# A change to a kernel

A Trainium2 kernel in Tile for eight cores. Each change is traced through the code before it is run; then its result is given, and at the end why.

## The inputs

From the reference program:

~~~python
D_MODEL = 2048
BATCH = 1
SEQ = 256
DEPTH = 1
GRID_W = 64
CTX_LEN = 256
HEAD_DIM = 128
MIX_WIDTH = D_MODEL
ATT_HEADS = MIX_WIDTH // 2 // HEAD_DIM
KV_HEADS = ATT_HEADS // 4
GROUP = ATT_HEADS // KV_HEADS
M_HEADS = (MIX_WIDTH - ATT_HEADS * HEAD_DIM) // HEAD_DIM
ATT_Q_W = ATT_HEADS * HEAD_DIM
KV_W = KV_HEADS * HEAD_DIM
M_W = M_HEADS * HEAD_DIM
N_GATES = 4 * M_HEADS
PROJ_WIDTH = ATT_Q_W + 2 * KV_W + 4 * M_W + N_GATES
SPLIT_POINTS = (ATT_Q_W, ATT_Q_W + KV_W, ATT_Q_W + 2 * KV_W, ATT_Q_W + 2 * KV_W + 2 * M_W,
                ATT_Q_W + 2 * KV_W + 3 * M_W, ATT_Q_W + 2 * KV_W + 4 * M_W)
AXIS_DIM = HEAD_DIM // 2
ROPE_THETA = 10000.0
Q_BLOCK = 128
MLSTM_CHUNK = 64
CONV_K = 5
D_FF = 256 * ((8 * D_MODEL // 3 + 255) // 256)
N_MOD = 9
RMS_EPS = 1e-6
kernel_name = 'hybrid_gqa_mlstm_macaron_dit_layer'
_drawn_inputs = setup_float32
def setup_float32(seed: int = 0) -> dict:
    key = jax.random.key(0)
    ks = jax.random.split(key, 20)
    D = D_MODEL
    nrm = lambda k, shape, scale: jax.random.normal(k, shape, jnp.float32) * scale
    f_bias = jnp.linspace(3.0, 6.0, M_HEADS, dtype=jnp.float32)
    gate_sel = jnp.array([0.0, 1.0, 0.0, 1.0], jnp.float32)
    gate_b = (nrm(ks[16], (DEPTH, 4, M_HEADS), 0.1)
              + gate_sel[None, :, None] * f_bias[None, None, :]).reshape(DEPTH, N_GATES)
    return {
        'x': nrm(ks[0], (BATCH, SEQ, D), 1.0),
        'c': nrm(ks[1], (BATCH, D), 1.0),
        'ctx': nrm(ks[2], (BATCH, CTX_LEN, D), 1.0),
        'c_ctx': nrm(ks[3], (D,), 1.0),
        'w_mod': nrm(ks[4], (DEPTH, D, N_MOD * D), 0.5 * D ** -0.5),
        'b_mod': nrm(ks[5], (DEPTH, N_MOD * D), 0.02),
        'g_norm': 1.0 + nrm(ks[6], (DEPTH, 3, D), 0.02),
        'w_ffn1_up': nrm(ks[7], (DEPTH, D, 2 * D_FF), D ** -0.5),
        'w_ffn1_down': nrm(ks[8], (DEPTH, D_FF, D), D_FF ** -0.5),
        'w_ffn2_up': nrm(ks[9], (DEPTH, D, 2 * D_FF), D ** -0.5),
        'w_ffn2_down': nrm(ks[10], (DEPTH, D_FF, D), D_FF ** -0.5),
        'w_in': nrm(ks[11], (DEPTH, D, PROJ_WIDTH), D ** -0.5),
        'q_gain': 1.0 + nrm(ks[12], (DEPTH, HEAD_DIM), 0.02),
        'k_gain': 1.0 + nrm(ks[13], (DEPTH, HEAD_DIM), 0.02),
        'conv_w': nrm(ks[14], (DEPTH, CONV_K, 2 * M_W), CONV_K ** -0.5),
        'conv_b': nrm(ks[15], (DEPTH, 2 * M_W), 0.02),
        'gate_b': gate_b,
        'm_gain': 1.0 + nrm(ks[17], (DEPTH, M_W), 0.02),
        'w_out': nrm(ks[18], (DEPTH, MIX_WIDTH, D), MIX_WIDTH ** -0.5),
        'g_final': 1.0 + nrm(ks[19], (D,), 0.02),
    }
def setup_float32(seed=0):
    import zlib
    import numpy as np
    out = dict(_drawn_inputs(seed))
    spreads = {}
    factors = {'b_mod': 3.204,
     'g_norm': 8.0,
     'q_gain': 8.0,
     'k_gain': 8.0,
     'conv_b': 64.0,
     'm_gain': 64.0,
     'g_final': 8.395,
     'conv_w': 4.446}
    for name, (base, spread) in spreads.items():
        noise = np.random.default_rng([zlib.crc32(name.encode()), seed]).standard_normal(out[name].shape)
        drawn = base * np.exp(spread * noise) if base else spread * noise
        out[name] = __import__('jax').numpy.asarray(drawn.astype(out[name].dtype))
    for name, factor in factors.items():
        out[name] = (out[name] * factor).astype(out[name].dtype)
    return out
def setup_inputs():
    return {k: jnp.asarray(v).astype(jnp.bfloat16) for k, v in setup_float32(0).items()}
~~~

## The kernel

This version passes the check below. Parts that the changes do not touch are left out, as marked.

~~~python
import math
import numpy as np
import ml_dtypes
import concourse.bass as bass
from concourse import mybir
F32 = mybir.dt.float32
BF = mybir.dt.bfloat16
ALU = mybir.AluOpType
ACT = mybir.ActivationFunctionType
AX = mybir.AxisListType
GROUPS = [list(range(8))]
D = 2048
KT = 16
FF = 704
EPS = 1e-6
HD = 128
LNSC = -0.5 * math.log(128.0)
# ... lines 18 to 49 left out
def kernel(tc, ins, outs):
# ... lines 51 to 58 left out
    with es:
        cp = es.enter_context(tc.sbuf_pool(name="const", bufs=1))
        wp = es.enter_context(tc.sbuf_pool(name="weights", bufs=1))
        xp = es.enter_context(tc.sbuf_pool(name="acts", bufs=1))
        sp = es.enter_context(tc.sbuf_pool(name="scratch", bufs=2))
        ps = es.enter_context(tc.psum_pool(name="ps", bufs=8))
        def bank(shape, dt=F32, name="bank"):
            return ps.tile(shape, dt, name=name, tag="b")
        def after(ins, earlier):
            tc.add_manual_dep(ins.ins, earlier.ins.name, mybir.DependencyInfo(mybir.DependencyClass.Sync, mybir.DependencyReason.DATA), reason="load pacing")
        held = []
# ... lines 70 to 81 left out
        def paced(t, src, depth=3):
            i = load(t, src)
            if len(flying) >= depth:
                after(i, flying[-depth])
            flying.append(i)
# ... lines 87 to 90 left out
        ident = cp.tile([128, 128], BF, name="ident")
# ... lines 92 to 97 left out
        for tt in range(2):
# ... lines 99 to 104 left out
        def load_wmod(ms, slot, ld=load):
            t = t16([128, KT, len(ms), 256], f"wmod{ms[0]}", slot)
            for i, m in enumerate(ms):
                for q in range(4):
                    ld(t[:, q * 4:(q + 1) * 4, i], wmv[:, q * 4:(q + 1) * 4, bass.ds(pid * 256 + m * D, 256)])
            return [t[:, :, i] for i in range(len(ms))]
# ... lines 111 to 131 left out
        for tt in range(2):
# ... lines 133 to 150 left out
        def rsqrt_act(dst, ssq, n, tag):
            p = dst.shape[0]
            nc.scalar.activation(dst, ssq, ACT.Ln, scale=1.0 / n, bias=epsc[0:p])
            nc.scalar.activation(dst, dst, ACT.Exp, scale=-0.5)
# ... lines 155 to 157 left out
        def evac(dst, src):
            evac_flip[0] ^= 1
            if evac_flip[0]:
                nc.scalar.activation(dst, src, ACT.Copy)
            else:
                nc.vector.tensor_copy(dst, src)
        E_ = mybir.EngineType
        region = [None]
        def fixed_order(*more):
            if region[0] is not None:
# ... lines 168 to 171 left out
        csf = cp.tile([128, KT, 2], F32, name="csf")
        nc.scalar.activation(csf[:].rearrange("p k v -> p v k"), craw[:], ACT.Silu)
        cs = cp.tile([128, KT, 2, 2], BF, name="cs")
        nc.vector.tensor_copy(cs[:, :, 0], csf[:])
        nc.vector.tensor_tensor(cs[:, :, 1], csf[:], cs[:, :, 0], op=ALU.subtract)
        pbm = bank([128, 64], BF, "pbm")
        bmT = cp.tile([128, 2, 9], F32, name="bmT")
        for j in range(2):
            nc.tensor.transpose(pbm[:, j * 16:j * 16 + 9], bm[:, j * 128:(j + 1) * 128], ident[0:9, 0:9])
        nc.vector.tensor_copy(bmT[:], pbm[:, 0:32].rearrange("p (j m) -> p j m", j=2)[:, :, 0:9])
        pgn = bank([128, 64], BF, "pgn")
        nc.tensor.transpose(pgn[:, 0:48], gn[:], ident[0:48, 0:48])
        gT = cp.tile([128, 3, 8, 2], F32, name="gT")
        nc.vector.tensor_copy(gT[:].rearrange("p i r j -> p (i r j)"), pgn[:, 0:48])
        def mods_matmul(wts, n, tag):
            pm = bank([128, n, 2, 2, 2], F32, "pm" + tag)
            def run(ms):
                for _ in one_by_one(ms):
                    pass
            def one_by_one(ms):
                for mi in ms:
                    for j in range(2):
                        for k in range(KT):
                            yield nc.tensor.matmul(pm[:, mi, j].rearrange("p a b -> p (a b)"), lhsT=wts[mi][:, k, j * 128:(j + 1) * 128],
                                             rhs=cs[:, k].rearrange("p a b -> p (a b)"), start=(k == 0), stop=(k == KT - 1))
            return pm, run, one_by_one
        def mods_mine(mine, pm, n, m0):
            for mi in range(n):
                nc.vector.tensor_tensor(mine[:, mi], pm[:, mi, :, 0],
                                        bmT[:, :, m0 + mi].unsqueeze(2).to_broadcast([128, 2, 2]), op=ALU.add)
            nc.vector.tensor_tensor(mine[:, 0:n], mine[:, 0:n], pm[:, :, :, 1], op=ALU.add)
# ... lines 203 to 208 left out
        def mods(wts, m0, tag):
            pm, run, _ = mods_matmul(wts, len(wts), tag)
            run(range(len(wts)))
            mine = cp.tile([128, len(wts), 2, 2], F32, name="mine" + tag)
            mods_mine(mine, pm, len(wts), m0)
            return mods_gather(mine, len(wts), tag)
        last_gain = [None]
        def gains_of(ev, ms, mg, i, vs, tag):
            res = {}
            for v in vs:
                G = cp.tile([128, 8, 2], F32, name=f"G{tag}{v}")
                nc.vector.scalar_tensor_tensor(G[:], in0=ev[:, :, mg, :, v], scalar=1.0, in1=gT[:, i], op0=ALU.add, op1=ALU.mult)
# ... lines 221 to 224 left out
        def gate_of(ev, m, v, half, tag):
            g = cp.tile([128, 8, 2], F32, name=f"gate{tag}{v}")
            nc.vector.tensor_scalar(g[:], ev[:, :, m, :, v], 0.5 if half else 1.0, None, op0=ALU.mult)
# ... lines 228 to 232 left out
        def token_norms(v):
            x = xt[v]
            ssq = sp.tile([128, 2], F32, name="ssqx", tag="ssqx")
            for tt in range(2):
                nc.scalar.activation(junk_x, x[:, tt], ACT.Square, accum_out=ssq[:, tt:tt + 1])
            r = sp.tile([128, 2], F32, name="rx", tag="rx")
            def scale():
                rsqrt_cols(r[:], ssq[:], D, "x")
                for tt in range(2):
                    nc.vector.tensor_scalar(x[:, tt], x[:, tt], r[:, tt:tt + 1], None, op0=ALU.mult)
            return scale
        def flip(v, q, tt):
            pt = bank([128, 8, 128], BF, "ptx")
            for kk in range(8):
                k = q * 8 + kk
                nc.tensor.transpose(pt[:, kk, :], xt[v][:, tt, k * 128:(k + 1) * 128], ident[:])
            evac(xn[q][:, :, v * 256 + tt * 128:v * 256 + (tt + 1) * 128], pt[:])
        def modulate(v, ks):
            G, S = gs1[v]
            for k in ks:
                h = xn[k // 8][:, k % 8, v * 256:(v + 1) * 256]
                nc.vector.tensor_scalar(h, h, G[:, k:k + 1], S[:, k:k + 1], op0=ALU.mult, op1=ALU.add)
        token_norms(0)()
        pmA, run_a, _ = mods_matmul(wmod0, 2, "A")
        run_a((0,))
        for q, tt in ((0, 0), (0, 1)):
# ... lines 259 to 261 left out
        mods_mine(mineA, pmA, 2, 0)
        for q, tt in ((1, 0), (1, 1)):
            flip(0, q, tt)
        scale_x1 = token_norms(1)
        warm0 = bank([128, 256], F32, "warm0")
        for _ in range(5):
# ... lines 268 to 273 left out
        for i in (1, 2):
            wu1.append(load_wu("w_ffn1_up", i, range(4), slot=1 + i))
        xown = cp.tile([64, D], BF, name="xown", tag="own")
# ... lines 277 to 279 left out
        small.append(lambda: load(sel[:], tabs["sel_b"][:, :]))
        ident_f = cp.tile([128, 128], F32, name="ident_f")
        small.append(lambda: load(ident_f[:], tabs["ident_f"][:, :]))
        masks = cp.tile([128, 2, 128], BF, name="masks")
        small.append(lambda: load(masks[:].rearrange("p a b -> p (a b)"), tabs["mask_b"][:, :]))
        edir = cp.tile([64, 2, 128], F32, name="edir")
        small.append(lambda: load(edir[:].rearrange("p a b -> p (a b)"), tabs["edir_f"][:, :]))
        rope = cp.tile([128, 2, 2, 128], F32, name="rope", tag="rope")
        small.append(lambda: load(rope[:].rearrange("p t a b -> p t (a b)"), tabs["rope_f"].rearrange("(t p) c -> p t c", p=128)))
        gains = cp.tile([128, 2, 128], BF, name="gains")
        small.append(lambda: load(gains[:, 0], ins["q_gain"][0].partition_broadcast(128)))
        small.append(lambda: load(gains[:, 1], ins["k_gain"][0].partition_broadcast(128)))
        gbr = cp.tile([128, 4], BF, name="gbr")
        for i, g in enumerate((1, 3, 0, 2)):
            small.append(lambda i=i, g=g: load(gbr[:, i:i + 1], ins["gate_b"][0, bass.ds(pid + g * 8, 1)].partition_broadcast(128)))
        cw = cp.tile([13, 128], BF, name="cw")
        small.append(lambda: load(cw[0:5, :], ins["conv_w"][0][:, bass.ds(pid * 128, 128)]))
        small.append(lambda: load(cw[5:10, :], ins["conv_w"][0][:, bass.ds(pid * 128 + 1024, 128)]))
        small.append(lambda: load(cw[10:12, :], ins["conv_b"][0].rearrange("(i c) -> i c", c=1024)[:, bass.ds(pid * 128, 128)]))
        small.append(lambda: load(cw[12:13, :], ins["m_gain"][0:1, bass.ds(pid * 128, 128)]))
        gfr = cp.tile([16, 128], BF, name="gfr")
        small.append(lambda: load(gfr[:], ins["g_final"].rearrange("(k p) -> k p", p=128)))
        wg32 = cp.tile([128, KT, 4, 8], BF, name="wg32")
        win = ins["w_in"][0].rearrange("(k p) c -> p k c", p=128)
        small.append(lambda: load(wg32[:].rearrange("p k g h -> p k (g h)"), win[:, :, 5632:5664]))
        wd1 = load_wd("w_ffn1_down", woven)
        wmod1 = load_wmod([2, 3], 0, woven)
        wmod1 += load_wmod([4], 1, paced)
        wi1 = t16([128, KT, 324], "wi1", 2)
        wi2 = t16([128, KT, 384], "wi2", 3)
        for t, c0, o, n in ((wi1, 132, pid * 64 + 1024, 64), (wi1, 196, pid * 128 + 3584, 128), (wi1, 0, pid * 128, 128),
                            (wi2, 256, pid * 128 + 2560, 128), (wi2, 128, pid * 128 + 1536, 128), (wi2, 0, pid * 128 + 4608, 128)):
            for q in range(4):
                paced(t[:, q * 4:(q + 1) * 4, c0:c0 + n], win[:, q * 4:(q + 1) * 4, bass.ds(o, n)])
        wmod2 = load_wmod([5, 6], 0, paced)
# ... lines 315 to 319 left out
        c40 = cp.tile([128, 1], F32, name="c40")
        nc.gpsimd.memset(c40[:], 40.0)
# ... lines 322 to 324 left out
        gfT = cp.tile([128, KT], F32, name="gfT")
        dg = cp.tile([128, 10, 128], BF, name="dg")
        ropeg = cp.tile([128, 2, 2, 2, 128], F32, name="ropeg")
        def mixer_constants():
# ... lines 329 to 331 left out
            pcw = bank([128, 64], BF, "pcw")
            nc.tensor.transpose(pcw[:, 0:13], cw[:], ident[0:13, 0:13])
            nc.tensor.transpose(pcw[:, 16:32], gfr[:], ident[0:16, 0:16])
            nc.vector.tensor_copy(cwT[:], pcw[:, 0:13])
            nc.vector.tensor_scalar(cb40[:], pcw[:, 10:12], 40.0, None, op0=ALU.add)
            nc.vector.tensor_copy(gfT[:], pcw[:, 16:32])
            for i in range(10):
                nc.vector.tensor_scalar(dg[:, i, :], ident[:], cwT[:, i:i + 1], None, op0=ALU.mult)
            for w in range(2):
                for tt in range(2):
                    nc.gpsimd.tensor_tensor(ropeg[:, w, tt, 0], rope[:, tt, 0], gains[:, w], op=ALU.mult)
                    gsw = gains[:, w].rearrange("p (a s d) -> p a s d", a=2, s=2)
                    for s in range(2):
                        nc.gpsimd.tensor_tensor(
                            ropeg[:, w, tt, 1].rearrange("p (a s d) -> p a s d", a=2, s=2)[:, :, s],
                            rope[:, tt, 1].rearrange("p (a s d) -> p a s d", a=2, s=2)[:, :, s],
                            gsw[:, :, 1 - s], op=ALU.mult)
        def ffn_up(act, wu, rhs, n, name, mid=None, rstd=None, first=0, hooks=None):
            for i, t in list(enumerate(wu))[first:]:
                wr = None
                if i == 2:
                    wr = xp.tile([128, KT, 2, 64], BF, name=name + "rem", tag="rem")
                    for q in range(4):
                        nc.gpsimd.tensor_copy(wr[:, q * 4:(q + 1) * 4], t[:, q * 4:(q + 1) * 4, :, 128:192])
                    if mid is not None:
                        mid()
                nb = 4 if i < 2 else 3
                banks = [bank([128, n], F32, "pu") for _ in range(nb)]
                cuts = [slice(0, 256), slice(256, 512)] if hooks and i == 0 else [slice(0, n)]
                for c in cuts:
                    for k in range(KT):
                        if k == 4 and i == 0 and mid is not None and rstd is not None:
# ... lines 364 to 366 left out
                        for b in range(nb):
                            w = t[:, k, b % 2, (b // 2) * 128:(b // 2 + 1) * 128] if b < 2 or i < 2 else wr[:, k].rearrange("p h c -> p (h c)")
                            nc.tensor.matmul(banks[b][:, c], lhsT=w, rhs=rhs(k)[:, c], start=(k == 0), stop=(k == KT - 1), skip_group_check=len(cuts) > 1)
                for f in range(2):
# ... lines 371 to 373 left out
                    s = sp.tile([128, 512], F32, name="silu_s", tag="silu_s", bufs=2)
                    if rstd is None:
                        nc.scalar.activation(s[0:m, 0:n], pa[0:m, :], ACT.Silu)
                        nc.vector.tensor_tensor(act[0:m, i * 2 + f, :], s[0:m, 0:n], pb, op=ALU.mult)
                        continue
                    w = n - 1
                    sh = sp.tile([128, 2], F32, name="shift", tag="shift")
                    nc.vector.tensor_copy(sh[0:m, 0:1], pa[0:m, w:n])
                    nc.vector.tensor_tensor(s[0:m, 0:w], pa[0:m, 0:w], rstd[0:m], op=ALU.mult)
                    nc.scalar.activation(s[0:m, 0:w], s[0:m, 0:w], ACT.Silu, bias=sh[0:m, 0:1])
                    nc.vector.tensor_copy(sh[0:m, 1:2], pb[:, w:n])
                    u = s[:, w:2 * w]
                    nc.vector.tensor_tensor(u[0:m], pb[:, 0:w], rstd[0:m] if m == 128 else rstd[64:128], op=ALU.mult)
                    nc.vector.scalar_tensor_tensor(act[0:m, i * 2 + f, :], in0=u[0:m], scalar=sh[0:m, 1:2], in1=s[0:m, 0:w], op0=ALU.add, op1=ALU.mult)
# ... lines 388 to 392 left out
        def down_block(part, c, tt, kl):
            b = bank([128, 512], F32, "pd")
            for j, (l, r) in enumerate(kl):
                nc.tensor.matmul(b[:], lhsT=l, rhs=r[:, c * 512:(c + 1) * 512], start=(j == 0), stop=(j == len(kl) - 1))
            evac(part[:, tt], b[:])
        def new_part():
            return sp.tile([128, 2, 512], BF, name="part", tag="part", bufs=4)
# ... lines 400 to 418 left out
        class Own:
            def __init__(self, recv, gate, prev, G, tag, xtag, raw=False):
                self.recv, self.gate, self.prev, self.G, self.tag = recv, gate, prev, G, tag
                self.x = cp.tile([128, KT, 32], F32, name="x" + tag, tag=xtag)
                self.xg = sp.tile([128, KT, 32], BF if raw else F32, name="xg" + tag, tag="hown" if raw else "xg", bufs=1)
                self.sq = sp.tile([128, KT, 32], BF, name="sq" + tag, tag="sq")
            def block(self, c, eng=nc.gpsimd):
                ks = slice(c * 4, c * 4 + 4)
                sm = bank([128, 4, 32], F32, "psum_" + self.tag)
# ... lines 428 to 432 left out
                nc.vector.tensor_tensor(x, sm[:], bc(self.gate[:, ks], 4), op=ALU.mult)
                nc.vector.tensor_tensor(x, x, self.prev[:, ks], op=ALU.add)
                nc.scalar.activation(self.sq[:, ks], x, ACT.Square)
                return eng.tensor_tensor(self.xg[:, ks], x, bc(self.G[:, ks], 4), op=ALU.mult)
            def rstd(self):
                p = bank([128, 32], F32, "pssq")
                for k in range(KT):
                    nc.tensor.matmul(p[:], lhsT=ones_b[:, 0:128], rhs=self.sq[:, k, :], start=(k == 0), stop=(k == KT - 1))
                r = sp.tile([128, 32], F32, name="r" + self.tag, tag="r32")
                rsqrt_act(r[:], p[:], D, self.tag)
                return r
            def half(self, q, r, S, h, eng=nc.vector):
                ks = slice(q * 8, (q + 1) * 8)
                g = self.xg[:, ks]
                eng.tensor_tensor(g, g, r[:].unsqueeze(1).to_broadcast([128, 8, 32]), op=ALU.mult)
                return eng.tensor_tensor(h[:, ks], g, bc(S[:, ks], 8), op=ALU.add)
            def new_h(self):
                return sp.tile([128, KT, 32], BF, name="h" + self.tag, tag="hown", bufs=1)
# ... lines 451 to 454 left out
        pt = bank([128, KT, 64], BF, "pxo")
        for k in range(KT):
            nc.tensor.transpose(pt[:, k, :], xown[:, k * 128:(k + 1) * 128], ident[0:64, 0:64])
        xT = cp.tile([128, KT, 64], BF, name="xT")
# ... lines 459 to 461 left out
        kT = cp.tile([128, 512], BF, name="kT")
# ... lines 463 to 465 left out
        qT = cp.tile([128, 256], BF, name="qT")
# ... lines 467 to 469 left out
        def head_rstd(srcs):
            ssq = sp.tile([128, 2], F32, name="hssq", tag="hssq")
            junk = sp.tile([128, 128], BF, name="hjunk", tag="hjunk")
            n = len(srcs)
            for i, src in enumerate(srcs):
                nc.scalar.activation(junk[:], src, ACT.Square, accum_out=ssq[:, i:i + 1])
            rsqrt_act(ssq[:, 0:n], ssq[:, 0:n], HD, "h")
            return ssq
        def roped(dst, src, r, which, tt):
            t1 = sp.tile([128, 128], F32, name="ro1", tag="ro1")
            t2 = sp.tile([128, 128], F32, name="ro2", tag="ro2")
            nc.vector.scalar_tensor_tensor(t1[:], in0=src, scalar=r, in1=ropeg[:, which, tt, 0], op0=ALU.mult, op1=ALU.mult)
            for s in range(2):
                nc.vector.scalar_tensor_tensor(v4(t2[:])[:, :, s], in0=v4(src)[:, :, 1 - s], scalar=r,
                                               in1=v4(ropeg[:, which, tt, 1])[:, :, s], op0=ALU.mult, op1=ALU.mult)
            nc.gpsimd.tensor_tensor(dst, t1[:], t2[:], op=ALU.add)
        def roped_raw(dst, src, which, tt):
            t1 = sp.tile([128, 128], F32, name="ro1", tag="ro1")
            t2 = sp.tile([128, 128], F32, name="ro2", tag="ro2")
            nc.vector.tensor_tensor(t1[:], src, ropeg[:, which, tt, 0], op=ALU.mult)
            for s in range(2):
                nc.vector.tensor_tensor(v4(t2[:])[:, :, s], v4(src)[:, :, 1 - s], v4(ropeg[:, which, tt, 1])[:, :, s], op=ALU.mult)
            nc.gpsimd.tensor_tensor(dst, t1[:], t2[:], op=ALU.add)
        def conv_in(h, cols, at={}, extra=None):
            pm = bank([128, 256], F32, "pmk")
            for k in range(KT):
                if k in at:
                    at[k]()
                nc.tensor.matmul(pm[:], lhsT=wi2[:, k, cols], rhs=h[:, k], start=(k == 0), stop=(k == KT - 1), skip_group_check=True)
                if extra is not None:
                    some(extra, 4)
            pad = cpads.pop(0)
            nc.scalar.activation(pad[:, 2:258], pm[:], ACT.Copy)
            return pad
        def conv_mm(pad, wi0, i):
            pc = bank([128, 256], F32, "pcv")
            for j in range(5):
                nc.tensor.matmul(pc[:], lhsT=dg[:, wi0 + j, :], rhs=pad[:, j:j + 256], start=(j == 0), stop=(j == 4))
            e = sp.tile([128, 256], F32, name="cexp", tag="f256")
            return pc, e
        def conv_silu(dst, pc, e, i, last=True):
            nc.scalar.activation(e[:], pc[:], ACT.Relu, bias=cb40[:, i:i + 1])
            nc.scalar.activation(e[:], e[:], ACT.Exp, scale=-1.0, bias=c40[:])
            nc.scalar.activation(e[:], e[:], ACT.Ln, bias=1.0)
            nc.scalar.activation(e[:], e[:], ACT.Exp, scale=-1.0)
            if last:
                conv_last(dst, pc, e, i)
        def conv_last(dst, pc, e, i):
            nc.vector.scalar_tensor_tensor(dst, in0=pc[:], scalar=cwT[:, 10 + i:11 + i], in1=e[:], op0=ALU.add, op1=ALU.mult)
# ... lines 519 to 522 left out
        Mr = cp.tile([64, 256], F32, name="Mr")
        nc.gpsimd.memset(Mr[:], 0.0)
# ... lines 525 to 527 left out
        def gate_add(src, tt):
            nc.vector.tensor_tensor(gx[:, tt], src, gbc[:], op=ALU.add)
        def gate_logs_a():
            nc.scalar.activation(gl[:], gx[:, :, 0:2], ACT.Abs)
            nc.scalar.activation(gl[:], gl[:], ACT.Exp, scale=-1.0)
            nc.scalar.activation(gl[:], gl[:], ACT.Ln, bias=1.0)
# ... lines 534 to 536 left out
        def gate_tr():
            pg = bank([128, 256], F32, "pg")
            for tt in range(2):
                nc.tensor.transpose(pg[:, tt * 128:(tt + 1) * 128], gcols[:, tt], ident_f[:])
            return pg
        def gate_rows(pg, t):
            a, cum = arows[t], cums[t]
            nc.vector.tensor_tensor_scan(cum[0:1, :], ones_b[0:1, :], pg[0:1, :], 0.0, op0=ALU.mult, op1=ALU.add)
            nc.vector.tensor_tensor_scan(cum[32:33, ::-1], ones_b[32:33, :], pg[32:33, ::-1], 0.0, op0=ALU.mult, op1=ALU.add)
            nc.vector.tensor_tensor(a[:], pg[64:128, :], cum[:], op=ALU.subtract)
            return a, cum
        def columns(p, row, name):
            for b in range(2):
                nc.tensor.transpose(p[:, b, :], row[:, b * 128:(b + 1) * 128], ident_f[0:64, 0:64])
            return cp.tile([128, 2, 2], F32, name=name)
        def read_columns(p, t):
            nc.vector.tensor_copy(t[:].rearrange("p d b -> p b d"), p[:, :, 0:64:32])
# ... lines 554 to 556 left out
        nmt = cp.tile([64, 1], F32, name="nmt")
        def some(it, n):
            for _ in range(n):
                next(it, None)
        kvm = cp.tile([128, 2, 2, 64], BF, name="kvm")
        kvt = cp.tile([128, 2, 8, 128], BF, name="kvt", tag="own")
# ... lines 563 to 566 left out
        def take_kv(v):
            a = kvall[v].rearrange("p r (t c) -> p t r c", t=2)
            for dst, o in ((kraw, 0), (vall, 4)):
                last = nc.vector.tensor_copy(dst[:, 2 * v:2 * v + 2].rearrange("p t (r c) -> p t r c", r=2), a[:, :, bass.ds(vkv * 2 + o, 2)])
            return last
        def ctx_heads(tt, extra=None, at={}):
            pb = bank([128, 196], F32, "pctx")
            for k in range(KT):
                if k in at:
                    at[k]()
                nc.tensor.matmul(pb[:], lhsT=tview(hc, tt, k), rhs=wi1[:, k, 128:324], start=(k == 0), stop=(k == KT - 1), skip_group_check=True)
                if extra is not None:
# ... lines 579 to 584 left out
        def latent_mm(tt, c, n, extra=None, at={}):
            pb = bank([128, n], F32, "plat")
            for k in range(KT):
                if k in at:
                    at[k]()
                nc.tensor.matmul(pb[:], lhsT=tview(hl, tt, k), rhs=wi1[:, k, c:c + n], start=(k == 0), stop=(k == KT - 1), skip_group_check=True)
                if extra is not None:
                    some(extra, 4)
            return pb
        def latent_values(tt):
            pb = latent_mm(tt, 196, 128)
            nc.scalar.activation(vm[:, 2 + tt, 0:128], pb[:], ACT.Copy)
        E = cp.tile([128, 2, 256], F32, name="E", tag="E")
        Fl = cp.tile([128, 2, 256], F32, name="Fl")
        qE = cp.tile([128, 2, 256], BF, name="qE")
        W = cp.tile([128, 2, 384], BF, name="W")
        Dms = [sp.tile([128, 384], F32, name="Dm", tag="silu_s", bufs=2) for _ in range(2)]
        def decay_logs(d, pB):
            sA, sB = d, 1 - d
            tB = slice(sB * 128, (sB + 1) * 128)
            nc.vector.tensor_scalar(Dms[d][:, 0:256], pB, acol[:, d, sA:sA + 1], 0.0, op0=ALU.add, op1=ALU.min)
            nc.vector.tensor_scalar(Dms[d][:, 256:384], pB[:, tB], acol[:, d, sB:sB + 1], 0.0, op0=ALU.add, op1=ALU.min)
        scale = HD ** -0.5
        mixT = cp.tile([128, 2, 256], BF, name="mixT")
        def scores(tt):
            pa = bank([128, 512], F32, "patt")
            nc.tensor.matmul(pa[:], lhsT=qT[:, tt * 128:(tt + 1) * 128], rhs=kT[:], start=True, stop=True)
            mx = sp.tile([128, 1], F32, name="mx", tag="mx")
            return pa, mx
        def row_max(at, tt):
            pa, mx = at
            nc.vector.tensor_reduce(mx[:], pa[:], axis=AX.X, op=ALU.max)
            nc.vector.tensor_scalar(mx[:], mx[:], qss[:, tt:tt + 1], -1.0, op0=ALU.mult, op1=ALU.mult)
        pbs = []
        qn = [sp.tile([128, 128], BF, name="kn", tag="kn", bufs=6) for _ in range(2)]
        kns = [sp.tile([128, 128], BF, name="kn", tag="kn", bufs=6) for _ in range(4)]
        kss = cp.tile([128, 4], F32, name="kss")
        qss = cp.tile([128, 2], F32, name="qss")
        junk = sp.tile([128, 128], BF, name="hjunk", tag="hjunk")
        def key_norms(v):
            for b in (2 * v, 2 * v + 1):
                nc.scalar.activation(junk[:], kraw[:, b], ACT.Square, accum_out=kss[:, b:b + 1])
            rsqrt_act(kss[:, 2 * v:2 * v + 2], kss[:, 2 * v:2 * v + 2], HD, "k")
        own_l = Own(None, gate_of(evB, 0, 1, True, "f1"), xT[:, :, 32:64], gs2[1][0], "l1", "xb")
        own_c = Own(None, gate_of(evB, 0, 0, True, "f1"), xT[:, :, 0:32], gs2[0][0], "c1", "xa")
        recv_l, recv_c, hl, hc = t8([128, 2, D], "recv_l"), t8([128, 2, D], "recv_c"), t8([128, KT, 256], "hl"), t8([128, KT, 256], "hc")
        own_c.recv, own_l.recv = recv_c, recv_l
        tiles_c, tiles_l = ffn_tiles(act1, wd1, 0), ffn_tiles(act1, wd1, 256)
        mid = ExitStack()
        cc = mid.enter_context(tc.collective(replica_groups=GROUPS, shared_outs=[recv_c[:], recv_l[:], hc[:], hl[:], kvt[:]], sems=14, stream="mid"))
        red_l, red_c = Reduce(cc, recv_l, cc.sems[0:4]), Reduce(cc, recv_c, cc.sems[4:8])
        ag_l, ag_c = Gather(cc, hl, cc.sems[8:10]), Gather(cc, hc, cc.sems[10:12])
# ... lines 637 to 644 stand in the diff
                ag.send(q, h)
            return last
        for c in range(4):
            part = new_part()
            for tt in range(2):
                down_block(part, c, tt, tiles_l(tt))
            red_l.send(c, part)
            if c >= 2:
                summed(red_l, own_l, c - 2)
        part = new_part()
        down_block(part, 0, 0, tiles_c(0))
        summed(red_l, own_l, 2)
        down_block(part, 0, 1, tiles_c(1))
        red_l.wait(3)
        red_c.send(0, part)
        own_l.block(3, nc.vector)
        part = new_part()
        down_block(part, 1, 0, tiles_c(0))
        spread(own_l, 1, ag_l)
        down_block(part, 1, 1, tiles_c(1))
        red_c.send(1, part)
        part = new_part()
        for tt in range(2):
            down_block(part, 2, tt, tiles_c(tt))
        red_c.send(2, part)
        ag_l.wait(0)
        ag_l.wait(1)
        red_c.wait(0)
        part = new_part()
        down_block(part, 3, 0, tiles_c(0))
        own_c.block(0, nc.vector)
        down_block(part, 3, 1, tiles_c(1))
        red_c.send(3, part)
        summed(red_c, own_c, 1)
        mineC = cp.tile([128, 4, 2, 2], F32, name="mineC")
        pbs.append(latent_mm(0, 0, 324, None, {4: lambda: summed(red_c, own_c, 2)}))
        gate_add(pbs[0][:, 128:132], 0)
# ... lines 682 to 695 stand in the diff
        for tt in range(2):
            nc.scalar.activation(junk[:], pbs[tt][:, 0:128], ACT.Square, accum_out=qss[:, tt:tt + 1])
        def silu_stage(which, part):
            for i, (pc, e) in which:
                if part == 0:
                    nc.scalar.activation(e[:], pc[:], ACT.Relu, bias=cb40[:, i:i + 1])
# ... lines 702 to 715 stand in the diff
        mqT = cp.tile([128, 256], BF, name="mqT")
        for st in range(4):
            silu_stage([(1, pcs[0])], st)
# ... lines 719 to 726 stand in the diff
        for tt, pb in enumerate((pb0, pb1)):
            gate_add(pb[:, 0:4], tt)
            last_kv = nc.vector.tensor_copy(kvm[:, 0, tt], pb[:, 4:68])
        gate_logs_a()
        gate_logs_v()
        for tt, pb in enumerate((pb0, pb1)):
            nc.scalar.activation(vm[:, tt, 0:128], pb[:, 68:196], ACT.Copy)
        inc_c = send_kv(cc, 0, cc.sems[13])
# ... lines 735 to 757 stand in the diff
        nc.vector.tensor_tensor(m0[32:33], mt[32:33], cum_c[32:33, 0:1], op=ALU.add)
        rows = cp.tile([64, 2, 256], F32, name="rows")
        nc.vector.tensor_scalar(rows[:, 0], Mr[:], m0[:], -1.0, op0=ALU.max, op1=ALU.mult)
        nc.vector.tensor_scalar(nmt[:], mt[:], -1.0, None, op0=ALU.mult)
        cc.wait_inc(cc.sems[13], inc_c, acquire=[kvall[0]])
        mid.close()
        nc.gpsimd.tensor_tensor(rows[:, 1], rows[:, 0], cum_l[:], op=ALU.subtract)
        nc.gpsimd.tensor_scalar(rows[:, 1], rows[:, 1], 41.0, None, op0=ALU.min)
        held.append(last_kv)
# ... lines 767 to 774 stand in the diff
        pBs = [pB0[:, 0:256], pB1[:]]
        for d in range(2):
# ... lines 777 to 804 stand in the diff
            nc.gpsimd.tensor_tensor(dv, dv, masks[:, d].unsqueeze(1).to_broadcast([128, 2, 128]), op=ALU.mult)
# ... lines 806 to 845 stand in the diff
            nc.tensor.matmul(p[:, d, :], lhsT=c0, rhs=qE[:, d], start=(d == 0), stop=False, skip_group_check=True)
            nc.tensor.matmul(p[:, d, :], lhsT=vs(sA), rhs=W[:, d, 0:256], start=False, stop=False, skip_group_check=True)
            nc.tensor.matmul(p[:, d, tB], lhsT=vs(sB), rhs=W[:, d, 256:384], start=False, stop=True, skip_group_check=True)
        def soft(pa, mx, tt):
            P = sp.tile([128, 512], BF, name="P", tag="silu_s", bufs=2)
            sm_ = sp.tile([128, 1], F32, name="sm_", tag="sm_")
            nc.scalar.activation(P[:], pa[:], ACT.Exp, bias=mx[:], scale=qss[:, tt:tt + 1], accum_out=sm_[:])
            return P, sm_
        pden = bank([128, 2, 256], F32, "pden")
        pnum = bank([128, 2, 256], F32, "pnum")
        den = cp.tile([128, 2, 256], F32, name="den", tag="E")
        for d in range(2):
            mix(pden, d, lambda s: ones_b[:, 0:128], C0[:, d, 128:129].to_broadcast([128, 128]))
        for d in range(2):
            mix(pnum, d, lambda s: vm[:, 2 + s, 0:128], C0[:, d, 0:128])
        trk = bank([128, 2, 128], BF, "trk")
        for b in range(2):
            nc.tensor.transpose(trk[:, b], kns[b][:], ident[:])
# ... lines 864 to 869 stand in the diff
            nc.scalar.activation(den[:, d], pden[:, d], ACT.Abs)
        Ps = [soft(*at0, 0)]
        for d in range(2):
            nc.vector.scalar_tensor_tensor(den[:, d], in0=den[:, d], scalar=1e18, in1=Fl[:, d], op0=ALU.min, op1=ALU.max)
        for f, b in ((ACT.Ln, None), (ACT.Exp, -1.0)):
# ... lines 875 to 880 stand in the diff
            nc.vector.tensor_scalar(P[:], P[:], sm_[:], None, op0=ALU.mult)
        weights(0)
        for d in range(2):
            nc.vector.tensor_tensor(den[:, d], pnum[:, d], den[:, d], op=ALU.mult)
        hs = cp.tile([128, 256], F32, name="hs", tag="wrow")
        nc.vector.tensor_tensor(hs[:], den[:, 0], den[:, 1], op=ALU.add)
        hsq = sp.tile([128, 256], BF, name="hsq", tag="hsq", bufs=1)
        nc.scalar.activation(hsq[:], hs[:], ACT.Square)
        pms = bank([128, 256], F32, "pms")
        ptb = bank([128, 2, 4, 128], BF, "pPT")
        po = bank([128, 2, 128], F32, "po")
        weights(1)
        for kt in range(4):
            nc.tensor.transpose(ptb[:, 0, kt, :], Ps[0][0][:, kt * 128:(kt + 1) * 128], ident[:])
        nc.tensor.matmul(pms[:], lhsT=ones_b[:, 0:128], rhs=hsq[:], start=True, stop=True)
        for kt in range(4):
            nc.tensor.transpose(ptb[:, 1, kt, :], Ps[1][0][:, kt * 128:(kt + 1) * 128], ident[:])
        rm = sp.tile([128, 256], F32, name="rm", tag="f256")
        rsqrt_act(rm[:], pms[:], HD, "m")
        nc.vector.scalar_tensor_tensor(hs[:], in0=gmo[:], scalar=cwT[:, 12:13], in1=hs[:], op0=ALU.mult, op1=ALU.mult)
        PTs = [sp.tile([128, 4, 128], BF, name="PT", tag="sq") for _ in range(2)]
        nc.vector.tensor_copy(PTs[0][:], ptb[:, 0])
        nc.vector.tensor_tensor(mixT[:, 1], hs[:], rm[:], op=ALU.mult)
        nc.scalar.activation(PTs[1][:], ptb[:, 1], ACT.Copy)
        for tt in range(2):
            for kt in range(4):
                nc.tensor.matmul(po[:, tt], lhsT=vall[:, kt, :], rhs=PTs[tt][:, kt, :], start=(kt == 0), stop=(kt == 3))
        nc.vector.tensor_copy(mixT[:, 0], po[:].rearrange("p a b -> p (a b)"))
        wd2 = load_wd("w_ffn2_down", paced)
        evC = mods_gather(mineC, 4, "C")
# ... lines 911 to 914 left out
        pds = {(c, tt): bank([128, 512], F32, "pd") for c in range(3) for tt in range(2)}
        out_mm(pds, 1, (0, 1, 2))
        wu2 = [load_wu("w_ffn2_up", 0, range(4), None, paced, 0)]
# ... lines 918 to 922 left out
        h3 = t8([128, KT, 264], "h3")
# ... lines 924 to 928 left out
        with tc.collective(replica_groups=GROUPS, shared_outs=[recv_m[:], h3[:, :, 0:256], r_all[:]], sems=9, stream="out") as cc:
            red_m = Reduce(cc, recv_m, cc.sems[0:4])
            for c in range(4):
                if c == 3:
                    pds.update({(3, tt): bank([128, 512], F32, "pd") for tt in range(2)})
# ... lines 934 to 941 left out
            warm = bank([128, 512], F32, "warm")
            def busy(n):
                for _ in range(n):
                    nc.tensor.matmul(warm[:], lhsT=ident[:], rhs=wo[:, 0, 0:512], start=True, stop=True)
            for c in range(4):
# ... lines 947 to 950 left out
                incs.append(cc.remote_dma_broadcast_einops(dst[:, ks], own_m.xg[:, ks], remote_sem=cc.sems[4 + c], repeat="R p k t -> S p k R t"))
            held.append(sent)
            wu2.extend(load_wu("w_ffn2_up", i, range(4), None, paced, i) for i in (1, 2))
            for c in range(4):
                cc.wait_inc(cc.sems[4 + c], incs[c], acquire=[h3[:, c * 4:c * 4 + 4, 0:256]])
            def send_rstd():
                r_m = own_m.rstd()
# ... lines 958 to 963 left out
        yo = cp.tile([32, D], BF, name="yo", tag="own")
        fin_r = cp.tile([128, 2, 16], F32, name="fin_r")
        with tc.collective(replica_groups=GROUPS, shared_outs=[recv_f[:], fin[:], fin_r[:]], sems=9, stream="last") as cc:
# ... lines 967 to 971 left out
            def rows_of(c):
                py = bank([32, 4, 128], BF, "py")
                for kk in range(4):
                    nc.tensor.transpose(py[:, kk, :], own_f.xg[:, c * 4 + kk, :], ident[:])
                cols = slice(c * 512, (c + 1) * 512)
                nc.vector.tensor_copy(yo[:, cols], py[:].rearrange("p a b -> p (a b)"))
                return lambda: incs.append(cc.remote_dma_broadcast_einops(fin[:, :, cols], yo[:, cols], remote_sem=cc.sems[4 + c],
                                                                          repeat="R (j a) d -> S (R j) a d", sizes={"j": 16}))
            prr = bank([32, 16], F32, "prr")
            def squares(ks):
                for k in ks:
                    nc.tensor.matmul(prr[:], lhsT=own_f.sq[:, k, :], rhs=ones_b[:, 0:16], start=(k == 0), stop=(k == KT - 1))
            for c in range(4):
                part = new_part()
                if c == 0:
                    bs = [bank([128, 512], F32, "pd") for _ in range(2)]
# ... lines 988 to 1007 left out
            squares(range(12, KT))
            send_rows = rows_of(3)
            rr = sp.tile([32, 16], F32, name="rr", tag="r32")
# ... lines 1011 to 1018 left out
        def scaled(eng, a, cols):
            y = fin[:, a, cols]
            if eng is nc.scalar:
                nc.scalar.activation(y, y, ACT.Copy, scale=fin_r[:, a, 0:1])
            else:
                nc.vector.tensor_scalar(y, y, fin_r[:, a, 0:1], None, op0=ALU.mult)
# ... lines 1025 to 1032 left out
~~~

## The check

Each version is built for the chip and then run in the instruction-level simulator with its race detector on. The run must end, and the outputs must be finite and agree with the reference within bounds. A version can fail by a data race, a semaphore race, a deadlock, NaN or inf, wrong values, a read of memory that it has not written, or a refusal by the build. The simulator fills memory that was never written with NaN and refuses most reads of bytes that still belong to an earlier tile. Tile gives a tile its slot at its first write; tiles of one tag take their slots in the order in which the code first writes them, while other ready work may be reordered; a deadlock over slots is found when the kernel is built. The race detector takes semaphore waits and drains, with what follows from them, as order. Queue order serves between TensorE's matmuls and transposes, except in the row-tile case below; on another engine it does not order a compute instruction's write after an earlier compute instruction's read, whatever the distance. It also counts as data races, when nothing orders them, two engines on one PSUM bank and 32-partition quadrant, reads included; two matmuls from different row tiles of one tiling mode into one bank and quadrant; and two Pool instructions in which different Q7 cores both read or both write the same 16 partitions, the cores being counted from each operand's start partition. A wait on an engine's compute instruction covers its earlier compute instructions. Most reads of SBUF or PSUM bytes last written under another tensor's name are refused, padding included.

## Change 1, to the kernel above

~~~diff
--- before.py
+++ after.py
@@ -637,8 +637,8 @@
         def summed(red, own, c):
             red.wait(c)
             own.block(c, nc.vector)
-        def spread(own, v, ag):
-            r = own.rstd()
+        def spread(own, v, ag, r=None):
+            r = own.rstd() if r is None else r
             h = own.new_h()
             for q in range(2):
                 last = own.half(q, r, gs2[v][1], h)
@@ -682,14 +682,13 @@
         nc.vector.tensor_copy(kvm[:, 1, 0], pbs[0][:, 132:196])
         nc.scalar.activation(vm[:, 2, 0:128], pbs[0][:, 196:324], ACT.Copy)
         roped_raw(qn[0][:], pbs[0][:, 0:128], 0, 0)
-        def spread_c():
-            held.append(spread(own_c, 0, ag_c))
-            gently = lambda t, src: paced(t, src, 2)
-            wmod2.extend(load_wmod([7, 8], 1, gently))
-        pbs.append(latent_mm(1, 0, 324, None, {3: lambda: summed(red_c, own_c, 3), 11: spread_c}))
+        r_c = []
+        pbs.append(latent_mm(1, 0, 324, None, {3: lambda: summed(red_c, own_c, 3), 14: lambda: r_c.append(own_c.rstd())}))
         gate_add(pbs[1][:, 128:132], 1)
         nc.vector.tensor_copy(kvm[:, 1, 1], pbs[1][:, 132:196])
         inc_l = send_kv(cc, 1, cc.sems[12])
+        held.append(spread(own_c, 0, ag_c, r_c[0]))
+        wmod2.extend(load_wmod([7, 8], 1, lambda t, src: paced(t, src, 2)))
         gate_logs_a()
         gate_logs_v()
         nc.scalar.activation(vm[:, 3, 0:128], pbs[1][:, 196:324], ACT.Copy)
@@ -702,14 +701,20 @@
                 else:
                     nc.scalar.activation(e[:], e[:], **(dict(func=ACT.Exp, scale=-1.0, bias=c40[:]), dict(func=ACT.Ln, bias=1.0), dict(func=ACT.Exp, scale=-1.0))[part - 1])
         pads = [conv_in(hl, slice(256, 384))]
+        pg_l = gate_tr()
         pmC, run_c, _ = mods_matmul(wmod2[0:2], 2, "C")
         run_c((0, 1))
-        pg_l = gate_tr()
         pcs = [conv_mm(pads[0], 5, 1)]
         roped_raw(qn[1][:], pbs[1][:, 0:128], 0, 1)
         cc.wait_inc(cc.sems[12], inc_l, acquire=[kvall[1]])
         a_l, cum_l = gate_rows(pg_l, "l")
         take_kv(1)
+        sml = bank([128, 2, 64], F32, "sml")
+        acol = columns(sml, a_l, "acol")
+        nc.vector.tensor_tensor_scan(Mr[0:1, :], a_l[0:1, :], a_l[0:1, :], -3e38, op0=ALU.max, op1=ALU.max)
+        mods_mine(mineC[:, 0:2], pmC, 2, 5)
+        nc.vector.tensor_tensor_scan(Mr[32:33, ::-1], a_l[32:33, ::-1], a_l[32:33, ::-1], -3e38, op0=ALU.max, op1=ALU.max)
+        read_columns(sml, acol)
         key_norms(1)
         rsqrt_act(qss[:], qss[:], HD, "q")
         mkT = cp.tile([128, 256], BF, name="mkT")
@@ -719,8 +724,6 @@
         for tt in range(2):
             roped(kns[2 + tt][:], kraw[:, 2 + tt], kss[:, 2 + tt:3 + tt], 1, tt)
         nc.vector.tensor_scalar(qss[:], qss[:], scale, None, op0=ALU.mult)
-        mods_mine(mineC[:, 0:2], pmC, 2, 5)
-        nc.vector.tensor_tensor_scan(Mr[0:1, :], a_l[0:1, :], a_l[0:1, :], -3e38, op0=ALU.max, op1=ALU.max)
         ag_c.wait(0)
         ag_c.wait(1)
         pb0, pb1 = ctx_heads(0), ctx_heads(1)
@@ -735,23 +738,13 @@
         pg_c = []
         pads.append(conv_in(hl, slice(128, 256), {8: lambda: pg_c.append(gate_tr())}))
         conv_last(mkT[:], *pcs[0], 1)
-        nc.vector.tensor_tensor_scan(Mr[32:33, ::-1], a_l[32:33, ::-1], a_l[32:33, ::-1], -3e38, op0=ALU.max, op1=ALU.max)
         a_c, cum_c = gate_rows(pg_c[0], "c")
         def query_conv():
             pcs.append(conv_mm(pads[1], 0, 0))
             for st in range(4):
                 silu_stage([(0, pcs[1])], st)
         pad_c = conv_in(hc, slice(256, 384), {6: query_conv})
-        sml = bank([128, 2, 64], F32, "sml")
-        acol = columns(sml, a_l, "acol")
-        trq = bank([128, 4, 128], BF, "trq")
-        for b, t in enumerate(qn + kns[2:4]):
-            nc.tensor.transpose(trq[:, b], t[:], ident[:])
-        nc.scalar.activation(qT[:], trq[:, 0:2].rearrange("p a b -> p (a b)"), ACT.Copy)
-        nc.scalar.activation(kT[:, 256:512], trq[:, 2:4].rearrange("p a b -> p (a b)"), ACT.Copy)
         mkTc = cp.tile([128, 256], BF, name="mkTc")
-        pc_c, e_c = conv_mm(pad_c, 5, 1)
-        conv_silu(None, pc_c, e_c, 1, False)
         nc.vector.tensor_reduce(mt[:], a_c[:], axis=AX.X, op=ALU.max)
         nc.vector.tensor_scalar(mt[:], mt[:], 0.0, None, op0=ALU.max)
         nc.vector.tensor_tensor(m0[0:1], mt[0:1], cum_c[0:1, 255:256], op=ALU.add)
@@ -767,8 +760,6 @@
         wo = t8([128, 2, D], "wo")
         for i in range(2):
             paced(wo[:, i], ins["w_out"][0][bass.ds(pid * 128 + i * 1024, 128), :])
-        wrow = cp.tile([64, 256], F32, name="wrow", tag="wrow")
-        nc.scalar.activation(wrow[:], a_c[:], ACT.Exp, bias=nmt[:])
         m0s = cp.tile([128, 2], F32, name="m0s")
         pB0 = bank([128, 260], F32, "pB")
         pB1 = bank([128, 256], F32, "pB")
@@ -777,28 +768,26 @@
             nc.tensor.matmul(pB0[:, 256 + d:257 + d], lhsT=edir[:, d, :], rhs=m0[:], start=True, stop=True)
         for d in range(2):
             nc.tensor.matmul(pBs[d], lhsT=edir[:, d, :], rhs=rows[:, 0], start=True, stop=True)
-        read_columns(sml, acol)
+        pc_c, e_c = conv_mm(pad_c, 5, 1)
+        wrow = cp.tile([64, 256], F32, name="wrow", tag="wrow")
+        nc.scalar.activation(wrow[:], a_c[:], ACT.Exp, bias=nmt[:])
+        trq = bank([128, 4, 128], BF, "trq")
+        for b, t in enumerate(qn + kns[2:4]):
+            nc.tensor.transpose(trq[:, b], t[:], ident[:])
+        nc.vector.tensor_scalar(m0s[:], pB0[:, 256:258], LNSC, None, op0=ALU.add)
+        decay_logs(0, pBs[0])
+        decay_logs(1, pBs[1])
         conv_last(mqT[:], *pcs[1], 0)
+        take_kv(0)
+        cs_c = [(1, (pc_c, e_c))]
         pS = bank([128, 2, 256], F32, "pS")
         for b in range(2):
             nc.tensor.matmul(pS[:, b, :], lhsT=mkT[:, b * 128:(b + 1) * 128], rhs=mqT[:], start=True, stop=True)
         pF = bank([128, 2, 256], F32, "pF")
         for d in range(2):
             nc.tensor.matmul(pF[:, d], lhsT=edir[:, d, :], rhs=rows[:, 1], start=True, stop=True)
-        pmo = bank([128, 256], F32, "pmo")
-        for k in range(KT):
-            nc.tensor.matmul(pmo[:], lhsT=wi2[:, k, 0:128], rhs=hl[:, k], start=(k == 0), stop=(k == KT - 1))
         smc = bank([128, 2, 64], F32, "smc")
         wgc = columns(smc, wrow, "wgc")
-        nc.vector.tensor_scalar(m0s[:], pB0[:, 256:258], LNSC, None, op0=ALU.add)
-        decay_logs(0, pBs[0])
-        decay_logs(1, pBs[1])
-        conv_last(mkTc[:], pc_c, e_c, 1)
-        take_kv(0)
-        read_columns(smc, wgc)
-        pkc = bank([128, 2, 128], BF, "pkc")
-        for tt in range(2):
-            nc.tensor.transpose(pkc[:, tt, :], mkTc[:, tt * 128:(tt + 1) * 128], ident[:])
         def decay(d):
             nc.scalar.activation(Dms[d][:], Dms[d][:], ACT.Exp, bias=lnsc[:])
             dv = Dms[d][:].rearrange("p (b s) -> p b s", b=3)[:, d:3:2 - d]
@@ -806,40 +795,46 @@
         def entering(d):
             nc.scalar.activation(E[:, d], pBs[d], ACT.Exp, bias=m0s[:, d:d + 1])
         entering(0)
+        silu_stage(cs_c, 0)
         decay(0)
+        silu_stage(cs_c, 1)
         entering(1)
+        silu_stage(cs_c, 2)
         decay(1)
+        silu_stage(cs_c, 3)
+        nc.scalar.activation(qT[:], trq[:, 0:2].rearrange("p a b -> p (a b)"), ACT.Copy)
+        nc.scalar.activation(kT[:, 256:512], trq[:, 2:4].rearrange("p a b -> p (a b)"), ACT.Copy)
         key_norms(0)
+        nc.vector.tensor_tensor(qE[:, 0], mqT[:], E[:, 0], op=ALU.mult)
         pmD, run_d, _ = mods_matmul(wmod2[2:4], 2, "D")
         run_d((0,))
-        kws = [sp.tile([128, 2, 128], BF, name="kw", tag="kw") for _ in range(2)]
-        nc.vector.tensor_tensor(qE[:, 0], mqT[:], E[:, 0], op=ALU.mult)
-        for d in range(2):
-            for b in range(2):
-                nc.vector.tensor_scalar(kws[d][:, b, :], pkc[:, b, :], wgc[:, d, b:b + 1], None, op0=ALU.mult)
-        nc.vector.tensor_tensor(qE[:, 1], mqT[:], E[:, 1], op=ALU.mult)
         def decayed(d):
             sB = 1 - d
             nc.vector.tensor_tensor(W[:, d, 0:256], Dms[d][:, 0:256], pS[:, d, :], op=ALU.mult)
             nc.vector.tensor_tensor(W[:, d, 256:384], Dms[d][:, 256:384], pS[:, sB, sB * 128:(sB + 1) * 128], op=ALU.mult)
+        read_columns(smc, wgc)
         decayed(0)
+        nc.vector.tensor_tensor(qE[:, 1], mqT[:], E[:, 1], op=ALU.mult)
+        conv_last(mkTc[:], pc_c, e_c, 1)
+        pkc = bank([128, 2, 128], BF, "pkc")
+        for tt in range(2):
+            nc.tensor.transpose(pkc[:, tt, :], mkTc[:, tt * 128:(tt + 1) * 128], ident[:])
+        kws = [sp.tile([128, 2, 128], BF, name="kw", tag="kw") for _ in range(2)]
+        for d in range(2):
+            for b in range(2):
+                nc.vector.tensor_scalar(kws[d][:, b, :], pkc[:, b, :], wgc[:, d, b:b + 1], None, op0=ALU.mult)
+        run_d((1,))
         pC = bank([128, 2, 129], F32, "pC")
         for d in range(2):
             for b in range(2):
                 nc.tensor.matmul(pC[:, d], lhsT=kws[d][:, b, :], rhs=vm[:, b, :], start=(b == 0), stop=(b == 1))
+        decayed(1)
         C0 = cp.tile([128, 2, 129], BF, name="C0")
         nc.vector.tensor_copy(C0[:], pC[:])
-        decayed(1)
         for tt in range(2):
             nc.vector.scalar_tensor_tensor(kns[tt][:], in0=kraw[:, tt], scalar=kss[:, tt:tt + 1], in1=gains[:, 1], op0=ALU.mult, op1=ALU.mult)
-        run_d((1,))
         mods_mine(mineC[:, 2:4], pmD, 2, 7)
         nc.scalar.activation(Fl[:], pF[:], ACT.Exp)
-        gmo = cp.tile([128, 256], F32, name="gmo")
-        nc.scalar.activation(gmo[:], pmo[:], ACT.Relu, bias=c40[:])
-        nc.scalar.activation(gmo[:], gmo[:], ACT.Exp, scale=-1.0, bias=c40[:])
-        nc.scalar.activation(gmo[:], gmo[:], ACT.Ln, bias=1.0)
-        nc.scalar.activation(gmo[:], gmo[:], ACT.Exp, scale=-1.0)
         def mix(p, d, vs, c0):
             sA, sB = d, 1 - d
             tB = slice(sB * 128, (sB + 1) * 128)
@@ -864,6 +859,9 @@
         nc.vector.tensor_copy(kT[:, 0:256], trk[:].rearrange("p a b -> p (a b)"))
         at0 = scores(0)
         at1 = scores(1)
+        pmo = bank([128, 256], F32, "pmo")
+        for k in range(KT):
+            nc.tensor.matmul(pmo[:], lhsT=wi2[:, k, 0:128], rhs=hl[:, k], start=(k == 0), stop=(k == KT - 1))
         row_max(at0, 0)
         row_max(at1, 1)
         for d in range(2):
@@ -875,6 +873,11 @@
             for d in range(2):
                 nc.scalar.activation(den[:, d], den[:, d], f, scale=1.0 if b is None else b)
         Ps.append(soft(*at1, 1))
+        gmo = cp.tile([128, 256], F32, name="gmo")
+        nc.scalar.activation(gmo[:], pmo[:], ACT.Relu, bias=c40[:])
+        nc.scalar.activation(gmo[:], gmo[:], ACT.Exp, scale=-1.0, bias=c40[:])
+        nc.scalar.activation(gmo[:], gmo[:], ACT.Ln, bias=1.0)
+        nc.scalar.activation(gmo[:], gmo[:], ACT.Exp, scale=-1.0)
         def weights(tt):
             P, sm_ = Ps[tt]
             nc.vector.reciprocal(sm_[:], sm_[:])
~~~

### Trace

1. The diff, hunk by hunk.
 - `spread` takes an optional `r`.
 - `spread_c` at k=11 of the second `latent_mm` is removed. `own_c.rstd()` runs at k=14, and `spread(own_c, 0, ag_c, r_c[0])` plus `load_wmod([7, 8], 1, ...)` follow `send_kv(cc, 1, ...)`.
 - `gate_tr` moves ahead of `run_c`. `sml`, `acol`, both `Mr` scans and `mods_mine(mineC[:, 0:2])` move ahead of `key_norms(1)`.
 - `trq`, `pc_c`, `wrow`, `m0s`, `decay_logs` and `take_kv(0)` move around the pB matmuls.
 - `conv_silu` for the context becomes four `silu_stage(cs_c, …)` calls between `entering` and `decay`. The qT/kT copies follow them.
 - `pkc`, `kws`, `run_d((1,))` and `decayed(1)` are reordered.
 - `pmo` moves after `scores`, and `gmo` after the second `soft`.

2. Does `r_c[0]` exist and hold finished data? `latent_mm` runs k=0..15 in Python and calls `at[14]`, so the list has one entry when `spread` reads it. `rstd` sums `self.sq[:, k]` for 16 k. Blocks 0, 1 and 2 come earlier, and block 3 comes from `3: lambda: summed(red_c, own_c, 3)`. All 16 columns are written before k=14. The result has tag "r32" in a two-slot pool; own_l's r and this one fit. The pssq matmuls open another bank than plat, so the start flag clears no bits of the open group. Closed.

3. Can the later `spread` hang across cores? Each core sends kv (sems[12]) and then the hc gather, before `cc.wait_inc(cc.sems[12], inc_l, ...)` and `ag_c.wait(0)`. Neither send depends on a wait printed after it. `hown` has one slot: h of l1 was written before, and its sends precede. The waits `ag_l.wait` and `red_c.wait` stay where they were. The increments and counts on the semaphores are unchanged. The insides of `send` are left out, but the calls keep their arguments.

4. `wmod2` grows from two to four entries before `wmod2[0:2]` and `wmod2[2:4]` are used. Slot 1 held `wmod1`'s module 4, whose readers precede `evB`, which is already used by `own_l`. The depth argument 2 is the same as in `gently`, and `held` receives the spread just before the loads as before.

5. PSUM slots, tag "b", 8 slots, in code order. At `sml`: plat0 was last read by the Square loop and `roped_raw(qn[0])`, plat1 by `roped_raw(qn[1])`, pmk by the pad copy, pg by `gate_rows`. All of these stand before `columns`. Left live: pmC, pcs[0], sml, so 3. `mods_mine` and `read_columns` then free two. pctx0 and pctx1 bring the count to 3, and the next pmk and pg reach 5 at most. After `conv_last(mkT...)` and `gate_rows`, pmk of hc and the query pcv are live, then the pcv alone.

6. The crowded stretch: pcv(query), pB0, pB1, pc_c, trq make 5. `conv_last(mqT...)` leaves 4. pS, pF and smc bring 7. `entering(1)` frees the pB pair, since `decay_logs` and `m0s` came before it; the kT copy frees trq, leaving pc_c, pS, pF, smc. pmD makes 5. `read_columns(smc, wgc)` and `conv_last(mkTc...)` free two, so pkc makes 4; the kws products free pkc, so pC makes 4 again. Before pden, `decayed(1)`, C0, `mods_mine` and Fl free pS, pC, pmD and pF; kws freed pkc. Then pden, pnum, trk, patt, patt, pmo: at most 6. pms, ptb and po arrive after the den reads and both `soft` calls and the pnum and pmo readers. The eight slots are never exceeded, so no first write needs a release coded later.

7. SBUF tags. "f256" has 2 slots: the e of mkT is released by `conv_last(mkT...)` before e_c's first write, now at `silu_stage(cs_c, 0)`. The e of mqT ends at `conv_last(mqT...)`, and rm comes long after. "silu_s": both Dms end at `decayed(0)` and `decayed(1)`, ahead of the first `soft`. "wrow": `hs` is first written after the wgc transposes. "E": den's first write (Abs) follows both qE products. "kn": qn and kns are six tiles on six slots. Closed.

8. Is anything read before it is written? acol: `read_columns` now stands ahead of `decay_logs`. m0s is written before `entering`. wgc is read back before kws. `pkc` transposes mkTc after `conv_last`. `trq` reads qn and kns[2:4], written by `roped_raw` and `roped`. qT and kT are copied before `scores`. kraw 0..1 comes from `take_kv(0)`, which follows `wait_inc` on sems[13], and `key_norms(0)` follows it. Both halves of Mr are scanned before `rows[:, 0]`. gmo is written before the `hs` product. No gap found.

9. Does `silu_stage(cs_c, st)` compute what `conv_silu` did? Relu with cb40[:, 1], then Exp(-1, c40), Ln(bias 1), Exp(-1): the same four stages, i = 1 and the same tile. Equal.

10. Is hl still intact when `pmo` reads it after `wo` is loaded? `wo` is a t8 tile coded before pmo in both versions, so hl was already live at that write. No further t8 or t16 allocation stands between the old and the new pmo; `wd2` and `wu2` come after it. wi2 likewise is held. Tile's release covers the later reader.

11. Bank rules: pmD holds two groups in one bank. The Trainium skill's PSUM page says a first_mm clears bits but not data, and group 0 is complete before `run_d((1,))`, so its sums stay. `pmD` is read only after both. Cross-engine uses of one bank are ordered by Tile per tensor. The K=64 operands (edir, and `columns`, whose sml call moved) start at partition 0, so no different row tile enters.

12. Forecast: no fault met. The riskiest new access is the later read of hl and wi2 by pmo, closed by `wd2 = load_wd(...)` and all other new loads standing after it. Left-out `send` and `load` bodies leave a small remainder.

Verdict before the run: it passes the check (chance of passing: 88 in 100).

### Result

The version passed the check.

## Why change 1 passed

A near version read memory that it had not written, or went out of bounds:

~~~text
concourse.bass_interp.WorkerFailure: Worker process crashed during simulation: 1 (exit code 1), 2 (exit code 1), 3 (exit code 1), 4 (exit code 1), 5 (exit code 1), 6 (exit code 1), 7 (exit code 1)
Worker 1 raised RuntimeError: Attempt to read data for sbuf tensor mqT_1513 (id: 147) accessed memory that's uninitialized
(The other workers' errors are in this exception's `raised`, and on stderr.)
~~~

From that version to this one:

~~~diff
--- before.py
+++ after.py
@@ -775,4 +775,10 @@
         for b, t in enumerate(qn + kns[2:4]):
             nc.tensor.transpose(trq[:, b], t[:], ident[:])
+        nc.vector.tensor_scalar(m0s[:], pB0[:, 256:258], LNSC, None, op0=ALU.add)
+        decay_logs(0, pBs[0])
+        decay_logs(1, pBs[1])
+        conv_last(mqT[:], *pcs[1], 0)
+        take_kv(0)
+        cs_c = [(1, (pc_c, e_c))]
         pS = bank([128, 2, 256], F32, "pS")
         for b in range(2):
@@ -783,10 +789,4 @@
         smc = bank([128, 2, 64], F32, "smc")
         wgc = columns(smc, wrow, "wgc")
-        nc.vector.tensor_scalar(m0s[:], pB0[:, 256:258], LNSC, None, op0=ALU.add)
-        decay_logs(0, pBs[0])
-        decay_logs(1, pBs[1])
-        conv_last(mqT[:], *pcs[1], 0)
-        take_kv(0)
-        cs_c = [(1, (pc_c, e_c))]
         def decay(d):
             nc.scalar.activation(Dms[d][:], Dms[d][:], ACT.Exp, bias=lnsc[:])
~~~

One place where this reorder breaks is the write of `mqT`. `conv_last(mqT[:], *pcs[1], 0)` is the line that writes it, and the pS matmuls use `rhs=mqT[:]`.

In the passing version, that call stands before `pS = bank([128, 2, 256], F32, "pS")`, so the tile's only printed writer is traced before its first reader.

In the near version the call stood after `wgc = columns(smc, wrow, "wgc")`, hence after the pS matmuls. Tile builds its dependencies from the accesses in the order the code writes them. A read traced before any write therefore has no producer to wait for. The message names `mqT_1513` and says the memory is uninitialized, which fits that read; it does not print the instruction, but the pS matmuls are the only printed reads of `mqT` that stand before its write there, since both `qE` products come later.

The rule comes from the check's text (a read of memory not written fails) together with Tile's program-order tracking. The moved block also carries `m0s`, `decay_logs`, `take_kv(0)` and `cs_c`. Their first readers, `entering`, `decay`, `key_norms(0)` and `silu_stage(cs_c, 0)`, stand after both positions, so only the `mqT` line was decisive.

On a chip. No chip run of this version is shown, and a pass in the simulator leaves that open.

The trace in hindsight. The forecast was right. Step 8 covered the deciding kind of check, but its list omits `mqT`, and step 12 named "the later read of hl and wi2 by pmo" as the riskiest access; the near version failed on the pS read of `mqT` instead.

Step 11 is false in "pmD holds two groups in one bank": `one_by_one` starts a group for each `mi` and each `j`, so `pmD` holds four, two of them from `run_d((0,))` and two from `run_d((1,))`. Each group is complete before the next one starts, so the conclusion survives.

Step 5's opening list omits pssq, which ends at `rsqrt_act`. Steps 3, 4 and 10 rested on left-out bodies of `send`, `t8`, `t16` and `load`; the pass settles those doubts for the simulator.

To carry over. When a change reorders a long Tile block, list each tile's first writer and first reader in printed order, including tiles written inside helpers such as `conv_last`, and check that no matmul now precedes its operand's writer.
